# A change to a kernel

A Trainium2 kernel in raw Bass. Each change is traced through the code before it is run; then its result is given, and at the end why.

## The inputs

From the reference program:

~~~python
D_MODEL = 1024
BATCH = 1
SEQ = 1024
DEPTH = 1
MEM_LEN = 256
EPS = 1e-6
CONV_WIDTH = 3
A_WIDTH = D_MODEL // 2
HEAD_DIM = 64
ATTN_WIDTH = D_MODEL // 2
N_Q_HEADS = ATTN_WIDTH // HEAD_DIM
N_KV_HEADS = N_Q_HEADS // 4
KV_WIDTH = N_KV_HEADS * HEAD_DIM
WINDOW = 128
BLOCK = 128
ROPE_THETA = 500000.0
ROT_DIM = HEAD_DIM // 4
MEM_HEADS = 4
MEM_HEAD_DIM = D_MODEL // 8
MEM_WIDTH = MEM_HEADS * MEM_HEAD_DIM
N_BRANCHES = 3
IN_SIZES = (A_WIDTH, A_WIDTH, A_WIDTH, A_WIDTH,
            ATTN_WIDTH, KV_WIDTH, KV_WIDTH, ATTN_WIDTH,
            MEM_WIDTH, MEM_WIDTH,
            N_BRANCHES * D_MODEL)
IN_WIDTH = sum(IN_SIZES)
kernel_name = "hybrid_gated_conv_swa_memxattn_block"
_drawn_inputs = setup_inputs
def setup_inputs(seed: int = 0) -> dict:
    key = jax.random.key(seed)
    ks = jax.random.split(key, 14)
    f32 = jnp.float32
    nrm = lambda k, shape, fan_in: jax.random.normal(k, shape, f32) * (fan_in ** -0.5)
    gain = lambda k, shape: 1.0 + 0.05 * jax.random.normal(k, shape, f32)
    return {
        "x": jax.random.normal(ks[0], (BATCH, SEQ, D_MODEL), f32),
        "mem": jax.random.normal(ks[1], (BATCH, MEM_LEN, D_MODEL), f32),
        "g_pre": gain(ks[2], (DEPTH, D_MODEL)),
        "w_in": nrm(ks[3], (DEPTH, D_MODEL, IN_WIDTH), D_MODEL),
        "w_conv": nrm(ks[4], (DEPTH, CONV_WIDTH, A_WIDTH), CONV_WIDTH),
        "attn_sink": 0.5 * jax.random.normal(ks[5], (DEPTH, N_Q_HEADS), f32),
        "g_mem": gain(ks[6], (DEPTH, D_MODEL)),
        "w_mem_kv": nrm(ks[7], (DEPTH, D_MODEL, 2 * MEM_WIDTH), D_MODEL),
        "w_up_a": nrm(ks[8], (DEPTH, A_WIDTH, D_MODEL), A_WIDTH),
        "w_up_b": nrm(ks[9], (DEPTH, ATTN_WIDTH, D_MODEL), ATTN_WIDTH),
        "w_up_m": nrm(ks[10], (DEPTH, MEM_WIDTH, D_MODEL), MEM_WIDTH),
        "w_out": nrm(ks[11], (DEPTH, D_MODEL, D_MODEL), D_MODEL),
        "g_post": gain(ks[12], (DEPTH, D_MODEL)),
    }
def setup_inputs(seed=0):
    import zlib
    import numpy as np
    out = dict(_drawn_inputs(seed))
    spreads = {}
    factors = {'attn_sink': 64.0, 'g_mem': 8.0, 'w_up_b': 5.012}
    for name, (base, spread) in spreads.items():
        noise = np.random.default_rng([zlib.crc32(name.encode()), seed]).standard_normal(out[name].shape)
        drawn = base * np.exp(spread * noise) if base else spread * noise
        out[name] = __import__('jax').numpy.asarray(drawn.astype(out[name].dtype))
    for name, factor in factors.items():
        out[name] = (out[name] * factor).astype(out[name].dtype)
    return out
~~~

## The kernel

This version passes the check below. Parts that the changes do not touch are left out, as marked.

~~~python
from contextlib import ExitStack, contextmanager
import numpy as np
import concourse.bass as bass
from concourse import mybir
P = 128
D = 1024
SEQ = 1024
KC = D // P
NB = SEQ // P
HALF = 512
AW = D // 2
AC = AW // P
HEAD = 64
GROUP = 4
HEADS = 8
MEM = 256
MHEADS = 4
WIN = 3 * P
EPS = 1e-6
ROPE_THETA = 500000.0
ROT = HEAD // 4
F32 = mybir.dt.float32
F32R = mybir.dt.float32r
ALU = mybir.AluOpType
ACT = mybir.ActivationFunctionType
AX = mybir.AxisListType
T_QKV = 0
T_CONV = T_QKV + 2 + AC
T_MA = T_CONV + 4 * AC
T_ZB = T_MA + 2 * KC
T_MQ = T_ZB + AC
T_MEM = T_MQ + AC
T_MB = T_MEM + 2 * MHEADS
T_ZM = T_MB + 2 * KC
T_MM = T_ZM + AC
T_OUT = T_MM + 2 * KC
# ... lines 37 to 43 left out
def await_count(eng, sem, count):
    if not (isinstance(count, int) and count == 0):
        eng.wait_ge(sem, count)
class Chain:
    def __init__(self, eng, sem):
        self.eng, self.sem, self.base, self.inside, self.turn = eng, sem, 0, 0, None
    def link(self, ins):
        self.inside += 1
        ins.then_inc(self.sem, 1)
        at = self.base + self.inside
        if self.turn is not None:
            i, first, per = self.turn
            at = (i - first) * per + at if first else i * per + at
        self.eng.wait_ge(self.sem, at)
    @contextmanager
    def loop(self, first, end, per):
        self.base, self.inside = self.base + self.inside, 0
        with self.eng.Fori(first, end) as i:
            self.turn = (i, first, per)
            yield i
        assert self.inside == per, (self.inside, per)
        self.base, self.inside, self.turn = self.base + per * (end - first), 0, None
def hybrid_layer(nc, x, mem, w8, wup, wmem, wout, g_pre, g_mem, g_post, w_conv, sink,
                 cos, sin, mask, ident_in, out):
    ctx = ExitStack()
    with ctx:
        def sb(name, shape, dt=F32):
            return ctx.enter_context(nc.sbuf_tensor(name, shape, dt))
        def psum(name, shape):
            return ctx.enter_context(nc.psum_tensor(name, shape, F32))
        def sem(name):
            return ctx.enter_context(nc.semaphore(name))
# ... lines 76 to 79 left out
        def two_names(name, shape):
            with nc.sbuf_tensor(name, shape, F32) as as_f32:
                pass
            return as_f32, sb(name + "_r", shape, F32R)
# ... lines 84 to 130 left out
        tout = area_a[:, TO0:TO0 + 2 * D].rearrange("p (b d) -> p b d", b=2)
        wo_hi = h_hi[:, :, :].rearrange("p k s -> p (k s)")
        wo_lo = h_lo[:, :, :].rearrange("p k s -> p (k s)")
        mb_hi = w_hi[:, :, :].rearrange("p b d -> p (b d)")
        mb_lo = w_lo[:, :, :].rearrange("p b d -> p (b d)")
        pm = psum("pm", [P, 2, SEQ])
        sa = psum("sa", [P, 3, HALF])
        pv = psum("pv", [P, HALF])
        x_landed = [sem(f"x_landed{b}") for b in range(NB)]
        ident_landed = sem("ident_landed")
        small_landed = sem("small_landed")
        st_cleared = sem("st_cleared")
        rope_landed = sem("rope_landed")
        mem_landed = sem("mem_landed")
        gpost_landed = sem("gpost_landed")
        wout_landed = [sem(f"wout_landed{n}") for n in range(2)]
        raw_landed = [sem(f"raw_landed{p}") for p in range(2)]
        xres_landed = [sem(f"xres_landed{p}") for p in range(2)]
        stored = [sem(f"stored{p}") for p in range(2)]
        ssq_act = sem("ssq_act")
        var_made, root_made, xs_made = sem("var_made"), sem("root_made"), sem("xs_made")
        x_turned, h_hi_made, h_made = sem("x_turned"), sem("h_hi_made"), sem("h_made")
        hi_made, lo_made = sem("hi_made"), sem("lo_made")
        tile_done = sem("tile_done")
        up_half_done = sem("up_half_done")
        drained = [sem(f"drained{p}") for p in range(2)]
        swapped, roped = sem("swapped"), sem("roped")
        v_turned, v_made = sem("v_turned"), sem("v_made")
        sig_made, y_made, y_hi_made, y_ready = sem("sig_made"), sem("y_made"), sem("y_hi_made"), sem("y_ready")
        k_split, k_doubled = sem("k_split"), sem("k_doubled")
        q_moved = sem("q_moved")
        q_staged, v_staged = sem("q_staged"), sem("v_staged")
        scored, masked, nm_ready, exped = sem("scored"), sem("masked"), sem("nm_ready"), sem("exped")
        p_ready, turned, pt_act, pt_dve = sem("p_ready"), sem("turned"), sem("pt_act"), sem("pt_dve")
        pv_done, o_taken = sem("pv_done"), sem("o_taken")
        memx_ready, mem_turned, mn_made = sem("memx_ready"), sem("mem_turned"), sem("mn_made")
        mq_staged, mscored, mnm_ready, mexped = sem("mq_staged"), sem("mscored"), sem("mnm_ready"), sem("mexped")
        mp_ready, mturned, merged_done = sem("mp_ready"), sem("mturned"), sem("merged_done")
        wo_hi_made, wo_lo_made = sem("wo_hi_made"), sem("wo_lo_made")
        mb_hi_made, mb_lo_made = sem("mb_hi_made"), sem("mb_lo_made")
        out_half_done = sem("out_half_done")
        sq_made, out_var, out_root, out_ready = sem("sq_made"), sem("out_var"), sem("out_root"), sem("out_ready")
        act_chain, dve_chain = sem("act_chain"), sem("dve_chain")
        block = ctx.enter_context(nc.Block())
        @block.sync
        def _(sp):
            for b in range(NB):
                sp.dma_start(area_m[:, b * D:(b + 1) * D], x[b * P:(b + 1) * P, :]).then_inc(x_landed[b], 16)
                if b == 1:
                    sp.dma_start(ident[:, :], ident_in).then_inc(ident_landed, 16)
                    sp.dma_start(gpre[:, :], g_pre).then_inc(ident_landed, 16)
                if b == 5:
                    sp.dma_start(raw[:, 0, :], w8[0]).then_inc(raw_landed[0], 16)
            sp.dma_start(raw[:, 1, :], w8[1]).then_inc(raw_landed[1], 16)
            for dst, src in ((gmem[:, :], g_mem), (wconv[:, :, :], w_conv), (sinkb[:, :], sink), (maskb[:, :], mask)):
                sp.dma_start(dst, src).then_inc(small_landed, 16)
            sp.wait_ge(x_turned, 8)
            sp.dma_start(cosb, cos).then_inc(rope_landed, 16)
            sp.dma_start(sinb, sin).then_inc(rope_landed, 16)
            with sp.Fori(1, T_MA // 2) as i:
                for p in range(2):
                    sp.wait_ge(lo_made, 2 * i + (p - 1))
                    sp.dma_start(raw[:, p, :], w8[2 * i + p]).then_inc(raw_landed[p], 16)
            def merge_loads(sp, i, t0, w8_0, up0):
                sp.wait_ge(lo_made, 2 * i + (t0 - 1))
                sp.dma_start(raw[:, 0, :], w8[i + w8_0]).then_inc(raw_landed[0], 16)
                sp.wait_ge(lo_made, 2 * i + t0)
                sp.dma_start(raw[:, 1, 0:AW], wup[i + up0]).then_inc(raw_landed[1], 16)
            with sp.Fori(0, KC) as i:
                merge_loads(sp, i, T_MA, T_MA, 0)
            n8 = T_MA + KC
            with sp.Fori(0, AC) as i:
                for p in range(2):
                    sp.wait_ge(lo_made, 2 * i + (T_ZB + p - 1))
                    sp.dma_start(raw[:, p, :], w8[2 * i + (n8 + p)]).then_inc(raw_landed[p], 16)
            n8 += 2 * AC
            sp.wait_ge(pv_done, 2 * NB)
            for b in range(2):
                sp.dma_start(memx[:, b, :], mem[b * P:(b + 1) * P, :]).then_inc(mem_landed, 16)
            with sp.Fori(0, MHEADS) as i:
                for p in range(2):
                    sp.wait_ge(lo_made, 2 * i + (T_MEM + p - 1))
                    sp.dma_start(raw[:, p, :], wmem[2 * i + p]).then_inc(raw_landed[p], 16)
            with sp.Fori(0, KC) as i:
                merge_loads(sp, i, T_MB, n8, KC)
            n8 += KC
            with sp.Fori(0, AC // 2) as i:
                for p in range(2):
                    sp.wait_ge(lo_made, 2 * i + (T_ZM + p - 1))
                    sp.dma_start(raw[:, p, :], w8[2 * i + (n8 + p)]).then_inc(raw_landed[p], 16)
            n8 += AC
            with sp.Fori(0, KC) as i:
                merge_loads(sp, i, T_MM, n8, 2 * KC)
            sp.wait_ge(y_ready, 3 * AC)
            for n in range(2):
                sp.dma_start(wout_raw[:, n * KC * HALF:(n + 1) * KC * HALF], wout[n]).then_inc(wout_landed[n], 16)
            sp.dma_start(gpostb, g_post).then_inc(gpost_landed, 16)
            sp.wait_ge(lo_made, T_OUT)
            for p in range(2):
                sp.dma_start(raw[:, p, :], x[p * P:(p + 1) * P, :]).then_inc(xres_landed[p], 16)
# ... lines 231 to 240 left out
                sp.dma_start(out[SEQ - P:SEQ, cols], tout[:, 1, cols]).then_inc(stored[1], 16)
            sp.wait_ge(stored[0], 16 * (NB // 2))
            sp.wait_ge(stored[1], 16 * (NB // 2 + 1))
        @block.gpsimd
        def _(pool):
            def low_part(p, nth, width=D):
                pool.wait_ge(hi_made, nth)
                nc.gpsimd.tensor_tensor(w_lo[:, p, 0:width], raw[:, p, 0:width], w_hi[:, p, 0:width].bitcast(F32),
                                        ALU.subtract).then_inc(lo_made, 1)
            low_part(0, 1)
            pool.wait_ge(x_turned, 8)
            nc.gpsimd.memset(q_swap, 0.0).then_inc(rope_landed, 16)
            low_part(1, 2)
            for t0, end, width in ((2, T_MA, D), (T_MA, T_ZB, AW), (T_ZB, T_MEM, D),
                                   (T_MB + 2, T_ZM, AW), (T_ZM, T_MM, D), (T_MM, T_OUT, AW)):
                if t0 == T_MB + 2:
                    pool.wait_ge(lo_made, t0)
                with pool.Fori(t0 // 2, end // 2) as i:
                    low_part(0, 2 * i + 1)
                    low_part(1, 2 * i + 2, width)
        @block.tensor
        def _(pe):
            def product(t_half, p, chunks, src_hi, src_lo, nth, first=0, last=None, ready=None):
                last = 2 * chunks if last is None else last
                if first == 0:
                    await_count(pe, drained[p], t_half)
                for step in range(first, last):
                    half, k = divmod(step, chunks)
                    if ready is not None:
                        ready(step)
                    if step == 0:
                        pe.wait_ge(hi_made, nth)
                        pe.wait_ge(lo_made, nth)
                    cols = slice(half * HALF, (half + 1) * HALF)
                    hi, lo = w_hi[:, p, k * P:(k + 1) * P], w_lo[:, p, k * P:(k + 1) * P]
                    pe.matmul(pm[:, p, cols], hi, src_hi[:, k, cols], start=(k == 0), stop=False)
                    pe.matmul(pm[:, p, cols], hi, src_lo[:, k, cols], start=False, stop=False)
                    mm = pe.matmul(pm[:, p, cols], lo, src_hi[:, k, cols], start=False, stop=(k == chunks - 1))
                    if step == 2 * chunks - 1:
                        mm.then_inc(tile_done, 1)
                    elif k == chunks - 1 and chunks == AC:
                        mm.then_inc(up_half_done, 1)
            def from_h(i, t0, q=0, first=0, last=None, ready=None):
                product((t0 + q) // 2 + i, q % 2, KC, h_hi, h_lo, 2 * i + (t0 + q + 1),
                        first, last, ready)
            def from_y(i, t0, first=0, last=None):
                product(t0 // 2 + i, 1, AC, y_hi, y_lo, 2 * i + (t0 + 2), first, last)
            spare = [sa[:, 0, :], sa[:, 1, :], sa[:, 2, :], pv[:, :]]
            def turn_x(n):
                half, k = divmod(n, KC)
                if k == 0:
                    pe.wait_ge(xs_made, 2 * half + 2)
                if n >= 4:
                    pe.wait_ge(h_made, n - 3)
                for b in range(4):
                    src = area_m[:, (4 * half + b) * D + k * P:(4 * half + b) * D + (k + 1) * P]
                    mm = pe.transpose(spare[n % 4][:, b * P:(b + 1) * P], src, ident[:, :])
                mm.then_inc(x_turned, 1)
            def turn_then_wait(step):
                if step % KC == 0:
                    for n in range(step, step + 4):
                        turn_x(n)
                elif step % KC <= 4:
                    turn_x(step + 3)
                pe.wait_ge(h_made, step + 1)
            pe.wait_ge(ident_landed, 32)
            for q in range(2 + AC):
                p = q % 2
                from_h(0, T_QKV, q, ready=turn_then_wait if q == 0 else None)
                if q == 2:
                    pe.wait_ge(drained[1], 1)
                    for n in range(2):
                        for b in range(4):
                            mm = pe.transpose(sa[:, n, b * P:(b + 1) * P],
                                              vT[:, (4 * n + b) * P:(4 * n + b + 1) * P], ident[:, :])
                        mm.then_inc(v_turned, 1)
            def conv_tile(j, q):
                product(2 * j + (T_CONV + q) // 2, q % 2, KC, h_hi, h_lo, 4 * j + (T_CONV + q + 1))
            with pe.Fori(0, AC - 1) as j:
                for q in range(4):
                    conv_tile(j, q)
            def scores(i, g, window):
                if g == 0:
                    pe.wait_ge(q_moved, 32 * i + 32)
                own = slice(g * HEAD, (g + 1) * HEAD)
                low = k_lo[own, window] if isinstance(window, slice) else k_lo_window[own, :]
                for h in range(GROUP):
                    b = h % 3
                    if h < 3:
                        await_count(pe, pt_dve, 2 * i + g)
                        await_count(pe, pt_act, 4 * i + 2 * g)
                        pe.wait_ge(v_made, 2)
                    else:
                        pe.wait_ge(masked, 8 * i + (4 * g + 1))
                    pe.matmul(sa[:, b, 0:WIN], q_stack[:, g, h, :], k_hi[g][:, window], start=True, stop=False)
                    pe.matmul(sa[:, b, 0:WIN], q_stack[own, g, h, :], low,
                              start=False, stop=True).then_inc(scored, 1)
            def turn_probs(i, g):
                pe.wait_ge(p_ready, 2 * i + (g + 1))
                for j, bank in enumerate((2, 0, 1)):
                    for h in range(GROUP):
                        mm = pe.transpose(sa[:, bank, h * P:(h + 1) * P], probs[:, h, j * P:(j + 1) * P], ident[:, :])
                    mm.then_inc(turned, 1)
            def values(i, g):
                if g == 0:
                    pe.wait_ge(v_staged, i + 1)
                    await_count(pe, o_taken, i)
                for j in range(3):
                    if j == 1:
                        pe.wait_ge(pt_dve, 2 * i + (g + 1))
                    else:
                        pe.wait_ge(pt_act, 4 * i + (2 * g + 1 + j // 2))
                    mm = pe.matmul(pv[:, :], vwin[:, j, g, :], probsT[:, j, :, :].rearrange("p h q -> p (h q)"),
                                   start=(g == 0 and j == 0), stop=(g == 1 and j == 2))
                mm.then_inc(pv_done, 1)
            def merge_a(i, window, first=False):
                if not first:
# ... lines 358 to 383 left out
            for q in range(AC):
                from_h(0, T_MQ, q)
                if q == 1:
                    pe.wait_ge(memx_ready, 1)
                    for n in range(4):
                        for kk in range(2):
                            for b in range(2):
                                k = 2 * n + kk
                                mm = pe.transpose(spare[n][:, kk * MEM + b * P:kk * MEM + (b + 1) * P],
                                                  memx[:, b, k * P:(k + 1) * P], ident[:, :])
                        mm.then_inc(mem_turned, 1)
            pe.wait_ge(mn_made, 4)
            parts = ((w_hi, mn_hi), (w_hi, mn_lo), (w_lo, mn_hi))
            for n in range(MHEADS):
# ... lines 398 to 400 left out
                for which, (w, m) in enumerate(parts):
                    if which == 2:
                        pe.wait_ge(lo_made, t + 1)
                    for k in range(KC):
                        mm = pe.matmul(pm[:, p, 0:MEM], w[:, p, k * P:(k + 1) * P], m[:, k, :],
                                       start=(which == 0 and k == 0), stop=(which == 2 and k == KC - 1))
                mm.then_inc(tile_done, 1)
            pe.wait_ge(drained[1], (T_MEM + MHEADS) // 2)
            for n in range(MHEADS):
                p, t = n % 2, T_MEM + MHEADS + n
                pe.wait_ge(hi_made, t + 1)
                for which, (w, m) in enumerate(parts):
                    if which == 2:
                        pe.wait_ge(lo_made, t + 1)
                    for kk in range(2):
                        for b in range(2):
                            mm = pe.matmul(pm[:, 1, b * HALF:(b + 1) * HALF], m[:, 2 * n + kk, b * P:(b + 1) * P],
                                           w[:, p, kk * AW:(kk + 1) * AW],
                                           start=(n == 0 and which == 0 and kk == 0),
                                           stop=(n == MHEADS - 1 and which == 2 and kk == 1))
                            if n < MHEADS - 1 and which == 0 and kk == 0 and b == 0:
                                mm.then_inc(drained[p], 1)
                mm.then_inc(tile_done, 1)
            with pe.Fori(0, KC) as i:
                from_h(i, T_MB, 0, 0, 3)
                pe.wait_ge(mq_staged, i + 1)
                pe.wait_ge(drained[1], (T_MEM + 8) // 2)
                for b in range(2):
                    pe.wait_ge(*((pt_act, i + 4 * NB), (pt_dve, i + 2 * NB))[b])
                    for h in range(2 * b, 2 * b + 2):
                        mm = pe.matmul(sa[:, b, (h % 2) * MEM:(h % 2 + 1) * MEM], mqz[:, h, :], mkT[:, h, :],
                                       start=True, stop=True)
                    mm.then_inc(mscored, 1)
                from_h(i, T_MB, 0, 3)
                pe.wait_ge(mp_ready, i + 1)
                for b in range(2):
                    for h in range(MHEADS):
                        mm = pe.transpose(sa[:, b, h * P:(h + 1) * P], mprobs[:, h, b * P:(b + 1) * P], ident[:, :])
                    mm.then_inc(mturned, 1)
                pe.wait_ge(y_ready, 2 * AC)
                from_y(i, T_MB, 0, 6)
# ... lines 442 to 444 left out
                for h in range(MHEADS):
                    for b in range(2):
                        mm = pe.matmul(pv[:, h * P:(h + 1) * P], mv[:, b, h * P:(h + 1) * P], mprobsT[:, b, h, :],
                                       start=(b == 0), stop=(b == 1))
                mm.then_inc(pv_done, 1)
                from_y(i, T_MB, 6)
            with pe.Fori(0, AC // 2) as i:
# ... lines 452 to 457 left out
            def out_block(i, p, first=False, last=False):
                b_no = 2 * i + p
                pe.wait_ge(drained[p], T_OUT // 2 + i)
                pe.wait_ge(mb_hi_made, b_no + 2)
                pe.wait_ge(mb_lo_made, b_no + 2)
                for half in range(2):
                    for k in range(KC):
                        if first:
                            pe.wait_ge(wo_lo_made, half * KC + k + 1)
                        n = half * KC + k
                        hi = mb_hi[:, (p * KC + k) * P:(p * KC + k + 1) * P]
                        lo = mb_lo[:, (p * KC + k) * P:(p * KC + k + 1) * P]
                        dst = pm[:, p, half * HALF:(half + 1) * HALF]
                        pe.matmul(dst, hi, wo_hi[:, n * HALF:(n + 1) * HALF], start=(k == 0), stop=False)
                        pe.matmul(dst, lo, wo_hi[:, n * HALF:(n + 1) * HALF], start=False, stop=False)
                        mm = pe.matmul(dst, hi, wo_lo[:, n * HALF:(n + 1) * HALF], start=False, stop=(k == KC - 1))
                    if half == 0 and last:
                        mm.then_inc(out_half_done, 1)
                mm.then_inc(tile_done, 1)
            out_block(0, 0, first=True)
            out_block(0, 1)
            with pe.Fori(1, NB // 2 - 1) as i:
                for p in range(2):
                    out_block(i, p)
            out_block(NB // 2 - 1, 0)
            out_block(NB // 2 - 1, 1, last=True)
        @block.scalar
        def _(act):
            def split_next(p, t_half, nth):
                act.wait_ge(raw_landed[p], 16 * t_half + 16)
                nc.scalar.activation(w_hi[:, p, :], raw[:, p, :], ACT.Copy).then_inc(hi_made, 1)
            def after_tile(t0, per, i, p):
                act.wait_ge(tile_done, per * i + (t0 + 1))
                split_next(p, (per // 2) * i + (t0 + 2) // 2, per * i + (t0 + 3))
            act.wait_ge(st_cleared, 1)
            nc.scalar.activation(st[:, 11, 0:1], st[:, 10, 0:1], ACT.Sqrt)
            def high_of_h(n):
                half, k = divmod(n, KC)
                bank = [sa[:, 0, :], sa[:, 1, :], sa[:, 2, :], pv[:, :]][n % 4]
                act.wait_ge(x_turned, n + 1)
                nc.scalar.activation(h_hi[:, k, half * HALF:(half + 1) * HALF], bank, ACT.Identity,
                                     scale=gpre[:, k:k + 1]).then_inc(h_hi_made, 1)
            def square_sum(b):
                act.wait_ge(x_landed[b], 16)
                nc.scalar.activation(area_a[:, b * D:(b + 1) * D], area_m[:, b * D:(b + 1) * D],
                                     ACT.Square, accum_out=st[:, 0, b:b + 1]).then_inc(ssq_act, 1)
            def roots(pair):
                cols = slice(2 * pair, 2 * pair + 2)
                act.wait_ge(var_made, pair + 1)
                nc.scalar.activation(st[:, 2, cols], st[:, 1, cols], ACT.Sqrt).then_inc(root_made, 1)
            for b in range(5):
                square_sum(b)
                if b in (1, 3):
                    roots(b // 2)
            act.wait_ge(ident_landed, 32)
            high_of_h(0)
            square_sum(5)
            for n in (1, 2):
                high_of_h(n)
            roots(2)
            split_next(0, 0, 1)
            for n in range(3, KC):
                high_of_h(n)
            for b in (6, 7):
                square_sum(b)
            roots(3)
            split_next(1, 0, 2)
            for n in range(KC, 2 * KC):
                high_of_h(n)
            act.wait_ge(h_made, 2 * KC)
            for q in range(2 + AC):
                p = q % 2
                act.wait_ge(tile_done, q + 1)
                if q == 1:
                    nc.scalar.copy(vT, pm[:, 1, :]).then_inc(drained[1], 1)
                else:
                    n = q if q == 0 else q - 1
                    if n:
                        act.wait_ge(roped, n)
                    else:
                        act.wait_ge(rope_landed, 48)
                    nc.scalar.copy(q_raw, pm[:, p, :]).then_inc(drained[p], 1)
                    act.wait_ge(drained[p], q // 2 + 1)
                    for row in (0, HEAD):
                        half_rot = ROT // 2
                        act.dma_start(q_swap[row:row + half_rot, :],
                                      q_raw[row + half_rot:row + ROT, :]).then_inc(swapped, 16)
                        act.dma_start(q_swap[row + half_rot:row + ROT, :],
                                      q_raw[row:row + half_rot, :]).then_inc(swapped, 16)
                split_next(p, (q + 2) // 2, q + 3)
                if q == 2:
                    for n in range(2):
                        act.wait_ge(v_turned, n + 1)
                        nc.scalar.copy(vtok[:, 4 * n:4 * n + 4, :],
                                       sa[:, n, :].rearrange("p (b d) -> p b d", b=4)).then_inc(v_made, 1)
                    act.wait_ge(k_split, 1)
                    for g in range(2):
                        own, other = slice(g * HEAD, (g + 1) * HEAD), slice((1 - g) * HEAD, (2 - g) * HEAD)
                        act.dma_start(k_hi_f32[g][other, :], k_hi_f32[g][own, :]).then_inc(k_doubled, 16)
            def conv_tiles(j):
                act.wait_ge(tile_done, 4 * j + (T_CONV + 1))
                act.wait_ge(drained[1], 2 * j + T_CONV // 2)
                nc.scalar.copy(conv_c, pm[:, 0, :]).then_inc(drained[0], 1)
                split_next(0, 2 * j + (T_CONV + 2) // 2, 4 * j + (T_CONV + 3))
                after_tile(T_CONV + 1, 4, j, 1)
                after_tile(T_CONV + 2, 4, j, 0)
            def conv_z(j):
                act.wait_ge(tile_done, 4 * j + (T_CONV + 4))
                act.wait_ge(drained[1], 2 * j + (T_CONV // 2 + 1))
                nc.scalar.activation(sig, pm[:, 1, :], ACT.Sigmoid).then_inc(sig_made, 1)
                split_next(1, 2 * j + (T_CONV + 5) // 2, 4 * j + (T_CONV + 6))
                act.wait_ge(y_made, j + 1)
                nc.scalar.activation(y_hi[:, j, :], sig, ACT.Copy).then_inc(y_hi_made, 1)
            with act.Fori(0, AC - 1) as j:
                conv_tiles(j)
                conv_z(j)
            def exps(i, g):
                act.wait_ge(nm_ready, 2 * i + (g + 1))
                nc.scalar.activation(st[:, 4, 4:8], st[:, 4, 0:4], ACT.Exp)
                for h in range(GROUP):
                    ins = nc.scalar.activation(probs[:, h, :], probs[:, h, :], ACT.Exp,
                                               bias=st[:, 3, h:h + 1], accum_out=st[:, 5, h:h + 1])
                ins.then_inc(exped, 1)
            def take_probs(i, g):
                await_count(act, pv_done, 2 * i + g)
                for n, (j, bank) in enumerate(((0, 2), (2, 1))):
                    act.wait_ge(turned, 6 * i + (3 * g + j + 1))
                    nc.scalar.copy(probsT[:, j, :, :],
                                   sa[:, bank, :].rearrange("p (h q) -> p h q", h=GROUP)).then_inc(pt_act, 1)
            def move_q(i):
                act.wait_ge(q_staged, i + 1)
                for g in range(2):
                    own, other = slice(g * HEAD, (g + 1) * HEAD), slice((1 - g) * HEAD, (2 - g) * HEAD)
                    act.dma_start(q_stack_f32[other, g, :, :], q_low[own, :, :]).then_inc(q_moved, 16)
            def merge_a(i, more=True):
                take_probs(i, 0)
                exps(i, 1)
                act.wait_ge(tile_done, 2 * i + (T_MA + 1))
                act.wait_ge(drained[1], i + T_MA // 2)
                nc.scalar.activation(sig, pm[:, 0, :], ACT.Sigmoid).then_inc(drained[0], 1)
                split_next(0, i + (T_MA + 2) // 2, 2 * i + (T_MA + 3))
                if more:
                    move_q(i + 1)
                take_probs(i, 1)
                act.wait_ge(tile_done, 2 * i + (T_MA + 2))
                split_next(1, i + (T_MA + 2) // 2, 2 * i + (T_MA + 4))
            move_q(0)
            conv_tiles(AC - 1)
# ... lines 606 to 614 left out
            def gated(i, q, t0, n0):
                p = q
                act.wait_ge(tile_done, 2 * i + (t0 + q + 1))
                act.wait_ge(y_ready, 2 * i + (n0 + q))
                nc.scalar.activation(sig, pm[:, p, :], ACT.Sigmoid).then_inc(sig_made, 1)
                split_next(p, i + (t0 + q + 2) // 2, 2 * i + (t0 + q + 3))
                act.wait_ge(y_made, 2 * i + (n0 + q + 1))
                nc.scalar.activation(y_hi[:, 2 * i + q, :], sig, ACT.Copy).then_inc(y_hi_made, 1)
# ... lines 623 to 630 left out
            for n in range(2 * MHEADS):
                p, t = n % 2, T_MEM + n
                act.wait_ge(tile_done, t + 1)
                if n < MHEADS:
                    nc.scalar.copy(mkT[:, n, :], pm[:, p, 0:MEM]).then_inc(drained[p], 1)
                elif n == 2 * MHEADS - 1:
                    nc.scalar.copy(mv, pm[:, 1, :].rearrange("p (b d) -> p b d", b=2)).then_inc(drained[1], 1)
                split_next(p, (t + 2) // 2, t + 3)
            act.wait_ge(y_ready, 2 * AC)
            with act.Fori(0, KC) as i:
# ... lines 641 to 647 left out
                nc.scalar.activation(sig, pm[:, 0, :], ACT.Sigmoid).then_inc(drained[0], 1)
                split_next(0, i + (T_MB + 2) // 2, 2 * i + (T_MB + 3))
                act.wait_ge(mturned, 2 * i + 1)
                act.wait_ge(pv_done, i + 2 * NB)
                nc.scalar.copy(mprobsT[:, 0, :, :],
                               sa[:, 0, :].rearrange("p (h q) -> p h q", h=MHEADS)).then_inc(pt_act, 1)
                act.wait_ge(tile_done, 2 * i + (T_MB + 2))
                split_next(1, i + (T_MB + 2) // 2, 2 * i + (T_MB + 4))
            act.wait_ge(merged_done, KC)
            with act.Fori(0, AC // 2) as i:
                for q in range(2):
                    gated(i, q, T_ZM, 2 * AC)
            def gate_m(i, more):
                act.wait_ge(tile_done, 2 * i + (T_MM + 1))
                act.wait_ge(merged_done, i + KC)
                nc.scalar.activation(sig, pm[:, 0, :], ACT.Sigmoid).then_inc(drained[0], 1)
                if more:
                    split_next(0, i + (T_MM + 2) // 2, 2 * i + (T_MM + 3))
                    act.wait_ge(tile_done, 2 * i + (T_MM + 2))
                    split_next(1, i + (T_MM + 2) // 2, 2 * i + (T_MM + 4))
            act.wait_ge(y_ready, 3 * AC)
            with act.Fori(0, KC - 1) as i:
                gate_m(i, True)
            gate_m(KC - 1, False)
            def wout_high(steps):
                for n in steps:
                    act.wait_ge(wout_landed[n // KC], 16)
                    nc.scalar.activation(wo_hi[:, n * HALF:(n + 1) * HALF], wout_raw[:, n * HALF:(n + 1) * HALF],
                                         ACT.Copy).then_inc(wo_hi_made, 1)
            def merged_high(p, at, k0=0, k1=KC):
                dst = mb_hi[:, (p * KC + k0) * P:(p * KC + k1) * P].rearrange("p (k q) -> p k q", k=k1 - k0)
                nc.scalar.activation(dst, merged[:, k0:k1, at], ACT.Copy).then_inc(mb_hi_made, 1)
# ... lines 680 to 686 left out
            def out_block(i, p, more, last=False):
                if last:
# ... lines 689 to 692 left out
                    nc.scalar.activation(squares[:, p, HALF:D], pm[:, p, HALF:D], ACT.Square,
                                         accum_out=st[:, 6, 3:4]).then_inc(sq_made, 1)
                else:
                    act.wait_ge(tile_done, 2 * i + (T_OUT + p + 1))
                    nc.scalar.activation(squares[:, p, :], pm[:, p, :], ACT.Square,
                                         accum_out=st[:, 6, p:p + 1]).then_inc(sq_made, 1)
                if more:
                    merged_high(p, bass.ds((2 * i + (p + 2)) * P, P))
                act.wait_ge(out_var, 2 * i + (p + 1))
                nc.scalar.activation(st[:, 8, p:p + 1], st[:, 7, p:p + 1], ACT.Sqrt).then_inc(out_root, 1)
            for p in range(2):
                out_block(0, p, True)
            with act.Fori(1, NB // 2 - 1) as i:
                for p in range(2):
                    out_block(i, p, True)
            out_block(NB // 2 - 1, 0, False)
            out_block(NB // 2 - 1, 1, False, last=True)
        @block.vector
        def _(dve):
            chain = Chain(dve, dve_chain)
            link = chain.link
            def inv_root(var, root, r, t):
                link(nc.vector.reciprocal(r, root))
                link(nc.vector.tensor_tensor(t, r, r, ALU.mult))
                link(nc.vector.tensor_tensor(t, t, var, ALU.mult))
                link(nc.vector.tensor_scalar(t, t, -0.5, 1.5, ALU.mult, ALU.add))
                link(nc.vector.tensor_tensor(r, r, t, ALU.mult))
            nc.vector.memset(st[:, :, :], 0.0).then_inc(st_cleared, 1)
            dve.wait_ge(st_cleared, 1)
            def scale_pair(pair):
                cols = slice(2 * pair, 2 * pair + 2)
                dve.wait_ge(ssq_act, 2 * pair + 2)
                nc.vector.tensor_scalar(st[:, 1, cols], st[:, 0, cols], 1.0 / D, EPS, ALU.mult,
                                        ALU.add).then_inc(var_made, 1)
                dve.wait_ge(var_made, pair + 1)
                dve.wait_ge(root_made, pair + 1)
                inv_root(st[:, 1, cols], st[:, 2, cols], st[:, 9, cols], st[:, 10, cols])
                for b in range(2 * pair, 2 * pair + 2):
                    ins = nc.vector.tensor_scalar(area_m[:, b * D:(b + 1) * D], area_m[:, b * D:(b + 1) * D],
                                                  st[:, 9, b:b + 1], None, ALU.mult)
                ins.then_inc(xs_made, 1)
            scale_pair(0)
            scale_pair(1)
            dve.wait_ge(ident_landed, 32)
            for n in range(2 * KC):
                half, k = divmod(n, KC)
                cols = slice(half * HALF, (half + 1) * HALF)
                bank = [sa[:, 0, :], sa[:, 1, :], sa[:, 2, :], pv[:, :]][n % 4]
                if n == 3:
                    scale_pair(2)
                if n == KC:
                    scale_pair(3)
                dve.wait_ge(h_hi_made, n + 1)
                nc.vector.scalar_tensor_tensor(out=h_lo[:, k, cols], in0=bank, scalar=gpre[:, k:k + 1],
                                               in1=h_hi[:, k, cols].bitcast(F32), op0=ALU.mult,
                                               op1=ALU.subtract).then_inc(h_made, 1)
            dve.wait_ge(rope_landed, 48)
            for n in range(1 + AC):
                dst = kT if n == 0 else qT[:, n - 1, :]
                dve.wait_ge(drained[0 if n == 0 else (n + 1) % 2], 1 if n == 0 else (n + 1) // 2 + 1)
                link(nc.vector.tensor_tensor(dst, q_raw, cosb, ALU.mult))
                dve.wait_ge(swapped, 64 * (n + 1))
                link(nc.vector.tensor_tensor(rot_t, q_swap, sinb, ALU.mult))
                nc.vector.tensor_tensor(dst, dst, rot_t, ALU.add).then_inc(roped, 1)
                if n == 0:
                    dve.wait_ge(roped, 1)
                    for g in range(2):
                        own = slice(g * HEAD, (g + 1) * HEAD)
                        link(nc.vector.tensor_copy(k_hi[g][own, :], kT[own, :]))
                        ins = nc.vector.tensor_tensor(k_lo[own, :], kT[own, :], k_hi_f32[g][own, :], ALU.subtract)
                    ins.then_inc(k_split, 1)
            dve.wait_ge(roped, 1 + AC)
            dve.wait_ge(small_landed, 64)
            nc.vector.memset(conv_cu[:, 0:1], 0.0)
            link(nc.vector.memset(conv_cu[:, SEQ + 1:SEQ + 2], 0.0))
            def tap_weight(j, tap):
                return wconv[:, tap, j:j + 1] if isinstance(j, int) else wconv[:, tap, bass.ds(j, 1)]
            def conv_tiles(j):
                dve.wait_ge(tile_done, 4 * j + (T_CONV + 2))
                dve.wait_ge(drained[0], 2 * j + (T_CONV // 2 + 1))
                nc.vector.tensor_tensor(conv_cu[:, 1:SEQ + 1], pm[:, 1, :], conv_c, ALU.mult).then_inc(drained[1], 1)
                dve.wait_ge(drained[1], 2 * j + (T_CONV // 2 + 1))
                link(nc.vector.tensor_scalar(conv_t, conv_cu[:, 0:SEQ], tap_weight(j, 0), None, ALU.mult))
                for tap in (1, 2):
                    link(nc.vector.scalar_tensor_tensor(out=conv_t, in0=conv_cu[:, tap:tap + SEQ],
                                                        scalar=tap_weight(j, tap), in1=conv_t,
                                                        op0=ALU.mult, op1=ALU.add))
                dve.wait_ge(tile_done, 4 * j + (T_CONV + 3))
                nc.vector.tensor_tensor(conv_t, pm[:, 0, :], conv_t, ALU.mult).then_inc(drained[0], 1)
            def conv_z(j):
                dve.wait_ge(sig_made, j + 1)
                dve.wait_ge(drained[0], 2 * j + (T_CONV // 2 + 2))
                nc.vector.tensor_tensor(sig, pm[:, 1, :], sig, ALU.mult).then_inc(drained[1], 1)
                dve.wait_ge(drained[1], 2 * j + (T_CONV // 2 + 2))
                nc.vector.tensor_tensor(sig, conv_t, sig, ALU.mult).then_inc(y_made, 1)
                dve.wait_ge(y_hi_made, j + 1)
                nc.vector.tensor_tensor(y_lo[:, j, :], sig, y_hi[:, j, :].bitcast(F32),
                                        ALU.subtract).then_inc(y_ready, 1)
                dve.wait_ge(y_ready, j + 1)
            with chain.loop(0, AC - 1, 3) as j:
# ... lines 793 to 796 left out
            def stage_q(i, at, window=None):
                await_count(dve, q_moved, 32 * i)
                own = [slice(g * HEAD, (g + 1) * HEAD) for g in range(2)]
                if window is not None:
                    nc.vector.tensor_copy(k_lo_window, k_lo[:, window].bitcast(F32))
                for g in range(2):
                    ins = nc.vector.tensor_copy(q_stack[own[g], g, :, :], qT[own[g], :, at])
                link(ins)
                for g in range(2):
                    ins = nc.vector.tensor_tensor(q_low[own[g], :, :], qT[own[g], :, at],
                                                  q_stack_f32[own[g], g, :, :], ALU.subtract)
                ins.then_inc(q_staged, 1)
# ... lines 809 to 821 left out
            def softmax_tail(i, g):
                dve.wait_ge(exped, 2 * i + (g + 1))
                link(nc.vector.tensor_tensor(st[:, 5, 4:8], st[:, 5, 0:4], st[:, 4, 4:8], ALU.add))
                link(nc.vector.reciprocal(st[:, 6, 0:4], st[:, 5, 4:8]))
                for h in range(GROUP):
                    ins = nc.vector.tensor_scalar(probs[:, h, :], probs[:, h, :], st[:, 6, h:h + 1], None, ALU.mult)
                ins.then_inc(p_ready, 1)
            def take_probs(i, g):
                dve.wait_ge(turned, 6 * i + (3 * g + 2))
                await_count(dve, pv_done, 2 * i + g)
                nc.vector.tensor_copy(probsT[:, 1, :, :],
                                      sa[:, 0, :].rearrange("p (h q) -> p h q", h=GROUP)).then_inc(pt_dve, 1)
            def take_output(i, at):
                dve.wait_ge(pv_done, 2 * i + 2)
                nc.vector.tensor_copy(qT[:, :, at], pv[:, :].rearrange("p (c q) -> p c q", c=AC)).then_inc(o_taken, 1)
            def merge_a(i, window, mask_at, before, after, after_window=None):
                if before is not None:
                    take_output(i - 1, before)
                link(nc.vector.tensor_copy(vwin[:, :, 0, 0:HEAD], vtok[:, window, 0:HEAD]))
                nc.vector.tensor_copy(vwin[:, :, 1, HEAD:P], vtok[:, window, HEAD:P]).then_inc(v_staged, 1)
                softmax_tail(i, 0)
                take_probs(i, 0)
                softmax_head(i, 1, mask_at)
                softmax_tail(i, 1)
                if after is not None:
                    stage_q(i + 1, after, after_window)
                take_probs(i, 1)
            def gate_up_a(i):
                dve.wait_ge(tile_done, 2 * i + (T_MA + 2))
                dve.wait_ge(drained[0], i + (T_MA // 2 + 1))
                at = i if isinstance(i, int) else bass.ds(i, 1)
                nc.vector.tensor_tensor(merged[:, at, :], sig, pm[:, 1, :], ALU.mult).then_inc(drained[1], 1)
            LINKS_A = 10
# ... lines 855 to 874 left out
            def gated(i, q, t0, n0):
                p = q
                dve.wait_ge(sig_made, 2 * i + (n0 + q + 1))
                nc.vector.tensor_tensor(sig, pm[:, p, :], sig, ALU.mult).then_inc(drained[p], 1)
                dve.wait_ge(drained[p], i + ((t0 + q) // 2 + 1))
                at = bass.ds(2 * i + q, 1)
                nc.vector.tensor_tensor(sig, qT[:, at, :], sig, ALU.mult).then_inc(y_made, 1)
                dve.wait_ge(y_hi_made, 2 * i + (n0 + q + 1))
                nc.vector.tensor_tensor(y_lo[:, at, :], sig, y_hi[:, at, :].bitcast(F32),
                                        ALU.subtract).then_inc(y_ready, 1)
                dve.wait_ge(y_ready, 2 * i + (n0 + q + 1))
# ... lines 886 to 900 left out
            def take_mq(q):
                dve.wait_ge(tile_done, T_MQ + q + 1)
                nc.vector.tensor_copy(qT[:, q, :], pm[:, q % 2, :]).then_inc(drained[q % 2], 1)
# ... lines 904 to 915 left out
            def memory_low(n):
                width = AW if n == T_MB + 1 - T_MEM else D
                dve.wait_ge(lo_made, T_MEM + n)
                dve.wait_ge(hi_made, T_MEM + n + 1)
                nc.vector.tensor_tensor(w_lo[:, n % 2, 0:width], raw[:, n % 2, 0:width],
                                        w_hi[:, n % 2, 0:width].bitcast(F32), ALU.subtract).then_inc(lo_made, 1)
# ... lines 922 to 929 left out
            def stage_mq(at):
                nc.vector.tensor_copy(mqz, qT[:, :, at]).then_inc(mq_staged, 1)
            def merge_in(i, t0, n0):
                dve.wait_ge(tile_done, 2 * i + (t0 + 2))
                dve.wait_ge(drained[0], i + (t0 // 2 + 1))
                nc.vector.tensor_tensor(sig, sig, pm[:, 1, :], ALU.mult).then_inc(drained[1], 1)
                dve.wait_ge(drained[1], i + (t0 // 2 + 1))
                at = i if isinstance(i, int) else bass.ds(i, 1)
                nc.vector.tensor_tensor(merged[:, at, :], merged[:, at, :], sig, ALU.add).then_inc(merged_done, 1)
            def merge_b(i, here, after):
# ... lines 940 to 959 left out
            LINKS_B = 3
# ... lines 961 to 972 left out
            def wout_low(steps):
                for n in steps:
                    dve.wait_ge(wo_hi_made, n + 1)
                    nc.vector.tensor_tensor(wo_lo[:, n * HALF:(n + 1) * HALF], wout_raw[:, n * HALF:(n + 1) * HALF],
                                            wo_hi[:, n * HALF:(n + 1) * HALF].bitcast(F32),
                                            ALU.subtract).then_inc(wo_lo_made, 1)
            def merged_low(p, at, nth, k0=0, k1=KC):
                cols = slice((p * KC + k0) * P, (p * KC + k1) * P)
                dve.wait_ge(mb_hi_made, nth)
                nc.vector.tensor_tensor(mb_lo[:, cols].rearrange("p (k q) -> p k q", k=k1 - k0), merged[:, k0:k1, at],
                                        mb_hi[:, cols].bitcast(F32).rearrange("p (k q) -> p k q", k=k1 - k0),
                                        ALU.subtract).then_inc(mb_lo_made, 1)
            def last_merge(half):
                cols = slice(half * HALF, (half + 1) * HALF)
                if half == 0:
                    dve.wait_ge(up_half_done, 3 * KC)
                    link(nc.vector.tensor_tensor(sig[:, cols], sig[:, cols], pm[:, 1, cols], ALU.mult))
                else:
                    dve.wait_ge(tile_done, T_OUT)
                    nc.vector.tensor_tensor(sig[:, cols], sig[:, cols], pm[:, 1, cols], ALU.mult).then_inc(drained[1], 1)
                    dve.wait_ge(drained[1], T_OUT // 2)
                nc.vector.tensor_tensor(merged[:, KC - 1, cols], merged[:, KC - 1, cols], sig[:, cols],
                                        ALU.add).then_inc(merged_done, 1)
# ... lines 996 to 1005 left out
            def out_block(i, p, more, last=False):
                halves = [slice(0, HALF), slice(HALF, D)] if last else [slice(0, D)]
                def times_g(cols):
                    return nc.vector.tensor_tensor(tout[:, p, cols], pm[:, p, cols], gpostb[:, cols], ALU.mult)
# ... lines 1010 to 1012 left out
                if last:
# ... lines 1014 to 1016 left out
                    link(nc.vector.tensor_tensor(total, st[:, 6, 2:3], st[:, 6, 3:4], ALU.add))
                else:
                    dve.wait_ge(sq_made, 2 * i + (p + 1))
                nc.vector.tensor_scalar(var, total, 1.0 / D, EPS, ALU.mult, ALU.add).then_inc(out_var, 1)
# ... lines 1021 to 1038 left out
def _units(np_, w, order):
    rows = w.shape[0]
    u = w.reshape(rows // P, P, w.shape[1] // P, P)[:, :, order, :]
    return np_.ascontiguousarray(u.transpose(2, 1, 0, 3)).reshape(len(order), P, rows)
# ... lines 1043 to 1056 left out
def kernel(x, mem, g_pre, w_in, w_conv, attn_sink, g_mem, w_mem_kv, w_up_a, w_up_b, w_up_m, w_out, g_post):
    import concourse.bacc as bacc
    from concourse.bass_utils import run_bass_kernel_spmd as run
    w_in = np.asarray(w_in)[0]
    pair = np.concatenate([np.r_[c * HEAD:(c + 1) * HEAD, (c + GROUP) * HEAD:(c + GROUP + 1) * HEAD]
                           for c in range(AC)])
    start = np.cumsum([0, AW, AW, AW, AW, AW, P, P, AW, AW, AW])
    a_b, a_c, a_x, a_z, b_q, b_k, b_v, b_z, m_q, m_z, gates = start
    cols = [np.arange(b_k, b_k + P), np.arange(b_v, b_v + P), b_q + pair]
    for c in range(AC):
        cols += [np.arange(s + c * P, s + (c + 1) * P) for s in (a_c, a_x, a_b, a_z)]
    cols += [np.arange(gates, gates + D), b_z + pair, np.arange(m_q, m_q + AW),
             np.arange(gates + D, gates + 2 * D), np.arange(m_z, m_z + AW),
             np.arange(gates + 2 * D, gates + 3 * D)]
    w8 = _units(np, w_in[:, np.concatenate(cols)], np.arange(w_in.shape[1] // P))
    wup = np.concatenate([_units(np, w, np.arange(KC)) for w in
                          (np.asarray(w_up_a)[0], np.asarray(w_up_b)[0][pair], np.asarray(w_up_m)[0])])
    w_kv = np.asarray(w_mem_kv)[0]
    wmem = np.concatenate([_units(np, w_kv, np.arange(MHEADS)),
# ... lines 1076 to 1079 left out
    def columns(g):
        return np.ascontiguousarray(np.asarray(g)[0].reshape(-1, P).T)
# ... lines 1082 to 1090 left out
    ins = [nc.dram_tensor(f"in_{n}", a.shape, F32, kind="ExternalInput").ap() for n, a in arrays.items()]
    out = nc.dram_tensor("out_0", (SEQ, D), F32, kind="ExternalOutput").ap()
# ... lines 1093 to 1096 left out
~~~

## The check

Each version is built for the chip and then run in the instruction-level simulator with its race detector on. The run must end, and the outputs must be finite and agree with the reference within bounds. A version can fail by a data race, a semaphore race, a deadlock, NaN or inf, wrong values, a read of memory that it has not written, or a refusal by the build. The simulator fills memory that was never written with NaN and refuses most reads of bytes that still belong to an earlier tile.

## Change 1, to the kernel above

~~~diff
--- before.py
+++ after.py
@@ -176,10 +176,9 @@
         def _(sp):
             for b in range(NB):
                 sp.dma_start(area_m[:, b * D:(b + 1) * D], x[b * P:(b + 1) * P, :]).then_inc(x_landed[b], 16)
-                if b == 1:
+                if b == 3:
                     sp.dma_start(ident[:, :], ident_in).then_inc(ident_landed, 16)
                     sp.dma_start(gpre[:, :], g_pre).then_inc(ident_landed, 16)
-                if b == 5:
                     sp.dma_start(raw[:, 0, :], w8[0]).then_inc(raw_landed[0], 16)
             sp.dma_start(raw[:, 1, :], w8[1]).then_inc(raw_landed[1], 16)
             for dst, src in ((gmem[:, :], g_mem), (wconv[:, :, :], w_conv), (sinkb[:, :], sink), (maskb[:, :], mask)):
@@ -286,18 +285,24 @@
             def from_y(i, t0, first=0, last=None):
                 product(t0 // 2 + i, 1, AC, y_hi, y_lo, 2 * i + (t0 + 2), first, last)
             spare = [sa[:, 0, :], sa[:, 1, :], sa[:, 2, :], pv[:, :]]
-            def turn_x(n):
+            def turn_x(n, pairs=(0, 1)):
                 half, k = divmod(n, KC)
-                if k == 0:
+                if k == 0 and n > 0:
                     pe.wait_ge(xs_made, 2 * half + 2)
                 if n >= 4:
                     pe.wait_ge(h_made, n - 3)
-                for b in range(4):
+                for b in [2 * pair + b for pair in pairs for b in range(2)]:
                     src = area_m[:, (4 * half + b) * D + k * P:(4 * half + b) * D + (k + 1) * P]
                     mm = pe.transpose(spare[n % 4][:, b * P:(b + 1) * P], src, ident[:, :])
-                mm.then_inc(x_turned, 1)
+                if pairs[-1] == 1:
+                    mm.then_inc(x_turned, 1)
             def turn_then_wait(step):
-                if step % KC == 0:
+                if step == 0:
+                    for pair in range(2):
+                        pe.wait_ge(xs_made, pair + 1)
+                        for n in range(4):
+                            turn_x(n, (pair,))
+                elif step == KC:
                     for n in range(step, step + 4):
                         turn_x(n)
                 elif step % KC <= 4:
@@ -505,22 +510,19 @@
                 cols = slice(2 * pair, 2 * pair + 2)
                 act.wait_ge(var_made, pair + 1)
                 nc.scalar.activation(st[:, 2, cols], st[:, 1, cols], ACT.Sqrt).then_inc(root_made, 1)
-            for b in range(5):
+            for b in range(4):
                 square_sum(b)
                 if b in (1, 3):
                     roots(b // 2)
+            split_next(0, 0, 1)
+            square_sum(4)
             act.wait_ge(ident_landed, 32)
-            high_of_h(0)
-            square_sum(5)
-            for n in (1, 2):
+            for n in range(KC):
                 high_of_h(n)
-            roots(2)
-            split_next(0, 0, 1)
-            for n in range(3, KC):
-                high_of_h(n)
-            for b in (6, 7):
-                square_sum(b)
-            roots(3)
+                if n in (2, 4, 5):
+                    square_sum({2: 5, 4: 6, 5: 7}[n])
+                if n in (2, 5):
+                    roots(n // 3 + 2)
             split_next(1, 0, 2)
             for n in range(KC, 2 * KC):
                 high_of_h(n)
@@ -738,10 +740,8 @@
                 half, k = divmod(n, KC)
                 cols = slice(half * HALF, (half + 1) * HALF)
                 bank = [sa[:, 0, :], sa[:, 1, :], sa[:, 2, :], pv[:, :]][n % 4]
-                if n == 3:
-                    scale_pair(2)
-                if n == KC:
-                    scale_pair(3)
+                if n in (3, 6):
+                    scale_pair(n // 3 + 1)
                 dve.wait_ge(h_hi_made, n + 1)
                 nc.vector.scalar_tensor_tensor(out=h_lo[:, k, cols], in0=bank, scalar=gpre[:, k:k + 1],
                                                in1=h_hi[:, k, cols].bitcast(F32), op0=ALU.mult,
~~~

### Trace

1. The diff, hunk by hunk.
 - SP: `ident`, `gpre` and `raw[:, 0]` are issued after x block 3; the semaphores are unchanged.
 - PE: `turn_x` gains `pairs`. Step 0 turns tiles 0..3 in two passes, touching `sa` banks 0..2, `pv`, `xs_made` and `x_turned`.
 - ACT: `split_next(0, 0, 1)` moves ahead of `square_sum(4)`. Squares 5, 6, 7 and roots 2, 3 interleave with `high_of_h` 0..7.
 - DVE: `scale_pair(3)` moves from n = 8 to n = 6.

2. SP loads. The order is x0..x3, ident, gpre, w8[0], x4..x7, w8[1]. The queue has no wait before `sp.wait_ge(x_turned, 8)`, so all loads are issued whatever the engines do. Each x block has its own semaphore. `ident_landed` reaches 32 only when both of its transfers have landed in full, and PE, ACT and DVE all wait for 32. `raw_landed[0]` receives 16 from w8[0]. The next load into `raw[:, 0]` comes at i = 1 behind `wait_ge(lo_made, 1)`. That increment is Pool's subtract of tile 0, itself behind `hi_made >= 1`, so both readers of `raw[:, 0]` have finished. Transfers on one queue need not complete in order, but no wait assumes that they do.

3. PE, step 0. Pair 0: `wait_ge(xs_made, 1)`, then n = 0..3 with b = 0, 1. These write columns 0:256 of sa0, sa1, sa2 and pv. `pairs[-1]` is 0, so nothing is incremented. Pair 1: `wait_ge(xs_made, 2)`, b = 2, 3, columns 256:512, and each n increments `x_turned`, giving 1, 2, 3, 4. Is the dropped wait (`k == 0 and n > 0`) replaced? At n = 0 the old wait was for 2; the caller now waits for 1 before reading blocks 0 and 1, and for 2 before blocks 2 and 3. `ins.then_inc(xs_made, 1)` sits on the second block of a pair, and the Vector queue is strict FIFO, so both scaled blocks are ready at each count.

4. Does `x_turned = n + 1` cover all four pieces of bank n? The pair 0 pieces come earlier on PE, and the Trainium skill's TensorE page says matmuls start and complete in program order. A transpose is a matmul in transpose mode. ACT reads bank 0 at `x_turned >= 1`, while PE's remaining pair 1 writes go to sa1, sa2 and pv. No two engines meet in one bank. Transposes clear written bits over a bank but leave data outside their own output, and nothing accumulates here, so columns 0:256 survive the second pass.

5. Remaining PE steps. Step 1 turns n = 4 (`h_made >= 1`), step 2 n = 5 (`>= 2`), step 3 n = 6, step 4 n = 7 (`>= 4`). Each reuses a bank after DVE's last read of it, and that DVE read follows ACT's through `h_hi_made`. Steps 5..7 turn nothing. Step 8 enters `elif step == KC`: n = 8 has k = 0 and n > 0, so it waits `xs_made >= 4`, with `h_made >= 5`. Steps 9..12 turn 12..15. All sixteen tiles are turned once, and `x_turned` ends at 16.

6. ACT order by hand: sq0, sq1, roots(0), sq2, sq3, roots(1), split 0, sq4, ident wait, high 0, 1, 2, sq5, roots(2), high 3, 4, sq6, high 5, sq7, roots(3), high 6, 7, split 1, high 8..15. The index `n // 3 + 2` gives 2 at n = 2 and 3 at n = 5. Within the n = 5 trip, sq7 precedes roots(3). Squares stay in block order, so `ssq_act >= 2 * pair + 2` still means the pair's two sums.

7. Can ACT and DVE block each other at pair 2? ACT's roots(2) needs `var_made >= 3`, which DVE makes at n = 3 after `h_hi_made >= 3` (high 0..2 are done) and `ssq_act >= 6` (sq5 is done). DVE then needs `root_made >= 3`, which roots(2) supplies. High 0..2 need `x_turned` 1..3, which PE gives from `xs_made` 2, independent of this pair.

8. Can pair 3 form a cycle? Roots(3) needs `var_made >= 4` from DVE at n = 6, after low parts 0..5, which need `h_hi_made` 6. High 5 has already been issued on ACT by then. High 5 itself needs `x_turned >= 6`, so PE turns n = 5 at step 2, after `h_made >= 2`. To reach there PE passes step 0's `hi_made >= 1` and `lo_made >= 1`: split 0 precedes all of this on ACT, waiting only on a load, and Pool's first instruction is `low_part(0, 1)`. DVE's n = 3 lies behind scale_pair(2), settled in step 7. DVE's n = 4 and 5 need high 4 and 5, hence turns 4 and 5, needing `h_made` only up to 3 along PE's path. There is no cycle. PE waits at step 5 for `h_made >= 6` and then at step 6 for 7, which follows scale_pair(3).

9. Does the early scale_pair(3) overwrite a live operand? It rewrites blocks 6 and 7 of `area_m` in place after `ssq_act >= 8`, so the squares have read them. PE reads them first at n = 8, behind `xs_made >= 4`. Its `st` columns 6:8 are separate from other pairs, and each dependent link keeps its wait. The chain still counts 5 links per pair, 20 in total, in program order before the loop base is used.

10. Aliases whose layout is among the omitted lines. `cosb`, `sinb` and `q_swap` are written after `x_turned >= 8`. Turn 7 needs `h_made >= 4`, which follows scale_pair(2) and so squares 0..5, as before. Squares 6 and 7 were formerly issued after high 7, thus already unordered against those writes; moving them earlier creates no new overlap. Could `w_hi[:, 0]` share bytes with square output? Squares 6 and 7 were already written after split 0. Only blocks 4 and 5 newly follow it, and `w_hi` stays live through the phases that use `area_a`. No printed line points to sharing, though the `w_hi` allocation itself is not visible.

11. Split 0 writes `w_hi[:, 0]` for the first time, so no earlier product is reading it. Split 1 still comes before high 8, and Pool's `low_part(1, 2)` still finds `hi_made >= 2` later. Its `x_turned >= 8` wait depends on high and low parts 0..3, not on split 1. No operand type, size or engine changed.

12. Weighing. No fault was found in counts, order, banks or indices. The riskiest new access is the unsignalled pair 0 transposes under the first `xs_made >= 1`, closed by `pe.wait_ge(xs_made, pair + 1)` and by the increment on each bank's later pair 1 transpose. The residual doubt is the omitted buffer layout. The forecast is that the version passes.

Verdict before the run: it passes the check (chance of passing: 94 in 100).

### Result

The version passed the check.

## Why change 1 passed

A near version deadlocked:

~~~text
DeadlockException: Deadlock detected!
simulate(): machine quiescent with 54 timeline(s) still parked — deadlock:
  core 0 I-3021: parked on SemWait { wait: SyncWait { sync_type: semaphore, id: 123, ant_name: Some("var_made"), wait_mode: sem_ge_imm, wait_value: Some(3), wait_reg: None }, receive_overhead_ns: 8 }
  core 0 I-333: parked on SemWait { wait: SyncWait { sync_type: semaphore, id: 126, ant_name: Some("x_turned"), wait_mode: sem_ge_imm, wait_value: Some(8), wait_reg: None }, receive_overhead_ns: 8 }
[cut]
~~~

From that version to this one:

~~~diff
--- before.py
+++ after.py
@@ -522,6 +522,6 @@
                 if n in (2, 4, 5):
                     square_sum({2: 5, 4: 6, 5: 7}[n])
-                    if n != 4:
-                        roots(2 if n == 2 else 3)
+                if n in (2, 5):
+                    roots(n // 3 + 2)
             split_next(1, 0, 2)
             for n in range(KC, 2 * KC):
@@ -741,5 +741,5 @@
                 cols = slice(half * HALF, (half + 1) * HALF)
                 bank = [sa[:, 0, :], sa[:, 1, :], sa[:, 2, :], pv[:, :]][n % 4]
-                if n in (4, 7):
+                if n in (3, 6):
                     scale_pair(n // 3 + 1)
                 dve.wait_ge(h_hi_made, n + 1)
~~~

The delicate place is the handshake between `roots` on ACT and `scale_pair` on DVE. ACT issues `roots(2)` after `high_of_h(2)`, so it waits for `var_made` 3 with `h_hi_made` at 3. DVE makes that count in `scale_pair(2)` at n = 3, after three low parts that need only `h_hi_made` 1, 2 and 3. `roots(3)` follows `high_of_h(5)`, and `scale_pair(3)` at n = 6 needs only `h_hi_made` 6. Both pairs meet exactly, with no high part to spare.

The near version called `scale_pair` at n = 4 and 7. DVE first had to pass n = 3, whose wait is `h_hi_made >= 4`, while ACT stood at `roots(2)` before `high_of_h(3)`. The message shows `var_made` parked at 3. It also shows `x_turned` parked at 8: turn 7 needs `h_made` 4, and DVE had made only 3. `if n in (3, 6):` breaks that cycle. The rewritten `roots` condition calls the same pairs at the same n.

The rule comes from the code: each wait's producer must be reachable without work queued behind that wait.

The split transposes hold because `xs_made` is awaited per pair and only the second pass increments `x_turned`. By the TensorE skill page matmuls complete in program order, so that increment covers both passes.

The trace in hindsight. The forecast was right. Step 7 decided it: `h_hi_made` 3 suffices for DVE to reach `scale_pair(2)`. Step 8 did the same for pair 3 with 6.

Step 8 is false in one number: "needing `h_made` only up to 3 along PE's path". Turn 5 comes at step 2, after the waits for `h_made` 1 and 2, and itself needs 2, so the true value is 2. Its conclusion stands.

Step 10 rested on left-out buffer layout for `area_a` and `w_hi`, and its words on how long `w_hi` stays live were a guess. The race detector's pass settles that doubt for the simulator only; no chip run is shown.

To carry over. When a wait on one engine and its producer on another are moved within interleaved loops, count how many iterations each side completes before it blocks. Here the low parts before `scale_pair` must need no more high parts than ACT issues before `roots`.
